# A change to a kernel

A Trainium2 kernel in raw Bass. Each change is traced through the code before it is run; then its result is given, and at the end why.

## The inputs

From the reference program:

~~~python
D_MODEL = 1024
BATCH = 1
SEQ = 256
DEPTH = 1
CHUNK = 64
CONV_DIM = D_MODEL
CONV_WIDTH = 31
GLA_HEADS = 4
GLA_DK = D_MODEL // 2
GLA_DV = D_MODEL
GLA_HK = GLA_DK // GLA_HEADS
GLA_HV = GLA_DV // GLA_HEADS
GATE_RANK = 16
GATE_TAU = 16.0
N_GROUPS = 8
EXPERTS_PER_GROUP = 8
N_EXPERTS = N_GROUPS * EXPERTS_PER_GROUP
TOP_K = 2
D_EXPERT = D_MODEL // 2
MOE_BLOCK = 128
LN_EPS = 1e-5
RMS_EPS = 1e-6
DEEPNORM_ALPHA = (2.0 * DEPTH) ** 0.25
DEEPNORM_BETA = (8.0 * DEPTH) ** -0.25
IN_SPLITS = (CONV_DIM, CONV_DIM, GLA_DK, GLA_DK, GLA_DV, GLA_DV, GATE_RANK, D_MODEL, D_MODEL)
D_IN_PROJ = sum(IN_SPLITS)
N_BRANCH = 4
BRANCH_W = D_MODEL // N_BRANCH
NEG_BIG = -1e30
LOG_FLOOR = 1e-30
HG_HEADS = 4
HG_DK = 128
HG_DV = BRANCH_W // HG_HEADS
POOL_WINDOWS = (2, 4, 8, 16)
POOL_GROUP = BRANCH_W // len(POOL_WINDOWS)
SA_HEADS = 4
SA_DH = BRANCH_W // SA_HEADS
IDX_HEADS = 8
IDX_DH = 64
TOPK_MAX = 256
Q_BLOCK = 128
N_MEM = 256
MEM_HEADS = 4
N_IN = sum(SPLIT_SIZES)
def setup_inputs(seed=0):
    out = dict(first_inputs(seed))
    for name, value in second_inputs(seed + 1).items():
        if name != "x":
            out[name + "_2"] = value
    return out
def setup_inputs(seed=0):
    import zlib
    import numpy as np
    out = dict(_drawn_inputs(seed))
    spreads = {}
    factors = {'b_in': 2.784,
     'conv_b': 3.034,
     'conv_ln_b': 4.501,
     'b_conv_out': 3.788,
     'b_gate_up': 2.757,
     'gla_norm_g': 2.8,
     'b_router_group': 5.668,
     'b_router_expert': 5.751,
     'norm_mem_2': 4.41}
    for name, (base, spread) in spreads.items():
        noise = np.random.default_rng([zlib.crc32(name.encode()), seed]).standard_normal(out[name].shape)
        drawn = base * np.exp(spread * noise) if base else spread * noise
        out[name] = __import__('jax').numpy.asarray(drawn.astype(out[name].dtype))
    for name, factor in factors.items():
        out[name] = (out[name] * factor).astype(out[name].dtype)
    return out
~~~

## The kernel

This version passes the check below. Parts that the changes do not touch are left out, as marked.

~~~python
from contextlib import ExitStack
import numpy as np
import concourse.bass as bass
from concourse import mybir
F32 = mybir.dt.float32
F32R = mybir.dt.float32r
I32 = mybir.dt.int32
ALU = mybir.AluOpType
ACT = mybir.ActivationFunctionType
AX = mybir.AxisListType.X
P = 128
T = 256
TT = T // P
D = 1024
DT = D // P
# ... lines 16 to 20 left out
GDK, GDV, RANK = 512, 1024, 16
NG, EPG, NE = 8, 8, 64
# ... lines 23 to 40 left out
ALPHA1 = 2.0 ** 0.25
# ... lines 42 to 52 left out
CONST_SIZES = dict(ident=P, after=P, before=P, ones=P, j1024=P, j256=P, j64=P, chunk_of=2,
# ... lines 54 to 66 left out
CON, NCON = columns(CONST_SIZES)
# ... lines 68 to 99 left out
class Banks:
    def __init__(self, sem, name):
        self.full = [sem(f"{name}_full{b}") for b in range(8)]
        self.free = [sem(f"{name}_free{b}") for b in range(8)]
        self.uses, self.place, self.turn = [0] * 8, {}, 0
    def take(self, pe, group):
        b = self.turn % 8
        self.turn += 1
        if self.uses[b]:
            pe.wait_ge(self.free[b], self.uses[b])
        self.uses[b] += 1
        self.place[group] = (b, self.uses[b])
        return b
    def wait_full(self, eng, group):
        b, n = self.place[group]
        eng.wait_ge(self.full[b], n)
        return b
    def wait_read(self, eng, group):
        b, n = self.place[group]
        eng.wait_ge(self.free[b], n)
    def free_of(self, group):
        return self.free[self.place[group][0]]
class Ring:
    def __init__(self, sem, name, slabs, places):
        self.slabs, self.places, self.last_group = slabs, dict(zip(slabs, places)), {}
        self.landed = {s: sem(f"{name}_landed{s}") for s in sorted(set(places))}
        self.count, self.before, last = {}, {}, {}
        for s, place in zip(slabs, places):
            self.before[s] = last.get(place)
            before = self.count[last[place]] if place in last else 0
            self.count[s] = before + 16 * (2 if s.startswith("br") else 0 if s == "a0" else 1)
            last[place] = s
# ... lines 132 to 142 left out
class Line:
    def __init__(self, eng):
        self.eng, self.count = eng, {}
    def done(self, ins, sem):
        ins.then_inc(sem, 1)
        self.count[sem.name] = self.count.get(sem.name, 0) + 1
        self.eng.wait_ge(sem, self.count[sem.name])
    def read(self, ins, banks, group):
        ins.then_inc(banks.free_of(group), 1)
        banks.wait_read(self.eng, group)
# ... lines 153 to 155 left out
           "gate0_0", "gate0_1", "gate2_0", "br02", "gate2_1", "o0", "o1"]
          + [f"ff{i}" for i in range(11)] + [f"dn{i}" for i in range(6)])
IN_SLABS = ["g0", "a1", "g1", "k", "v0", "v1", "q", "r0", "r1", "ga0", "ga1", "gb0", "gb1"]
IN_COLS = dict(a0=O_A, a1=O_A + 512, g0=O_G, g1=O_G + 512, k=O_K, q=O_Q, v0=O_V, v1=O_V + 512,
# ... lines 160 to 166 stand in the diff
    def __init__(self, nc, ctx, d):
        self.nc, self.ctx, self.d = nc, ctx, d
        self.names, self.lines = {}, {}
        sb = lambda name, cols, dt=F32: ctx.enter_context(nc.sbuf_tensor(name, [P, cols], dt))
        with nc.sbuf_tensor("shared", [P, SHARED_COLS], F32) as self.shared:
# ... lines 172 to 179 left out
        self.con = sb("con", NCON)
# ... lines 181 to 188 left out
        self.psum = ctx.enter_context(nc.psum_tensor("psum", [P, 8, 512], F32))
# ... lines 190 to 197 left out
    def line(self, name, eng):
        return self.lines.setdefault(name, Line(eng))
    def A(self, slot, cols=2048, at=0):
        if slot >= 4:
            a = (slot - 4) * 2048 + at
            return self.shared[:, a:a + cols]
        return self.arena[:, slot * 2048 + at:slot * 2048 + at + cols]
    def parts(self, slot, cols=2048, at=0):
# ... lines 206 to 214 left out
    def tiles(self, slot, n, w=T, at=0):
        return self.A(slot, n * w, at).rearrange("p (k t) -> p k t", k=n)
    def c(self, name):
        a, n = CON[name]
        return self.con[:, a:a + n]
# ... lines 220 to 222 left out
    def v(self, name, i=0, n=1):
        a = VEC[name][0] + i
        return self.vec[:, a:a + n]
# ... lines 226 to 231 left out
    def gain(self, name):
        place = dict(b_out=(self.arena, 2 * 2048 + D), ln1_g=(self.arena, 3 * 2048), ln1_b=(self.arena, 3 * 2048 + D),
                     ln2_g=(self.rowbuf, 0), ln2_b=(self.rowbuf, D), n_mix_post=(self.arena, 3 * 2048),
                     n_ffn_pre=(self.arena, 3 * 2048 + D), n_ffn_post=(self.rowbuf, 0))
        buf, at = place[name]
        return buf[:, at:at + D]
    def load_gain(self, sp, name):
        sp.dma_start(self.gain(name), self.d["gains"][GAINS.index(name)]).then_inc(self.sem("gains_in"), 16)
    def wait_gain(self, eng, name):
        eng.wait_ge(self.sem("gains_in"), 16 * (GAINS.index(name) + 1))
    def w_gate_up(self):
        return self.rowbuf[0:RANK + 1, 0:GDK]
    def f_low(self, rows=RANK):
# ... lines 245 to 255 left out
def pe_group(K, pe, banks, group, weights, acts, out=(slice(0, P), slice(0, T)), bias=None):
# ... lines 257 to 263 left out
    m.then_inc(banks.full[b], 1)
def ps_cols(K, b, n):
    return K.psum[:, b, 0:n]
def keep_clocked(K, pe, banks, group, n):
# ... lines 268 to 270 left out
    m.then_inc(banks.full[b], 1)
    pe.drain().then_inc(banks.free[b], 1)
def pe_slab_tiles(K, pe, banks, ring, slab, groups, acts, first=0, last=True):
# ... lines 274 to 279 left out
def pe_mean_by_tile(K, pe, banks, group, x, sem):
# ... lines 281 to 284 left out
    m.then_inc(banks.full[b], 1)
def turn_rows(K, pe, banks, name, rows, t, halves=(0, 1)):
    for half in halves:
# ... lines 288 to 291 left out
        m.then_inc(banks.full[b], 1)
def turned(K, banks, name, t, half):
    return K.psum[:, banks.place[f"{name}{t}_{half}"][0], :].rearrange("p (k t) -> p k t", k=4)
def act_squares(K, line, out, x, wanted, sem):
    for m in range(DT):
        line.eng.wait_ge(K.sem(wanted), m + 1)
        line.done(line.eng.activation(out[:, m, :], x[:, m, :], ACT.Square), K.sem(sem))
def act_affine(K, line, out, x, gain, shift, wanted, sem):
    for m in range(DT):
        line.eng.wait_ge(K.sem(wanted), m + 1)
        line.done(line.eng.activation(out[:, m, :], x[:, m, :], ACT.Identity, bias=K.v(shift, m), scale=K.v(gain, m)),
                  K.sem(sem))
def dve_centre(K, line, banks, group, x, sem):
    b = banks.wait_full(line.eng, group)
    for m in range(DT):
        ins = line.eng.tensor_tensor(x[:, m, :], x[:, m, :], K.psum[:, b, 0:T], ALU.subtract)
        if m < DT - 1:
            line.done(ins, K.sem(sem))
        else:
            line.read(ins, banks, group)
            line.eng.sem_inc(K.sem(sem), 1)
# ... lines 313 to 316 left out
def act_std(K, line, banks, group, out, eps):
    b = banks.wait_full(line.eng, group)
    line.read(line.eng.activation(out, K.psum[:, b, 0:T], ACT.Sqrt, bias=K.c(eps)), banks, group)
def dve_rstd(K, line, banks, group, out):
    banks.wait_read(line.eng, group)
    line.done(line.eng.reciprocal(out, out), K.sem("dve_steps"))
# ... lines 323 to 327 left out
class InSplit:
# ... lines 329 to 332 left out
        self.K = K
# ... lines 334 to 344 left out
    def wait_read(self, eng, n):
        slab, i = self.SLABS[n // 4], n % 4
        if slab not in self.ROWS:
            name = slab[:-1] if slab[-1] in "01" else slab
            self.K.banks1.wait_full(eng, f"{name}{i + (4 if slab[-1] == '1' else 0)}")
        elif i == 3:
            self.K.banks1.wait_full(eng, f"{slab}_{TT - 1}")
        else:
            eng.wait_ge(self.K.sem("rows_read"), 3 * self.ROWS.index(slab) + i + 1)
    def high(self, L, n):
# ... lines 355 to 357 left out
        L.done(L.eng.activation(self.part(n, 0), src, ACT.Copy), self.K.sem("in_high"))
# ... lines 359 to 365 left out
class EndSplit:
    UNITS, CONV = 16, 8
    READ, FIRST = 3 * len(InSplit.ROWS), 4 * len(InSplit.SLABS)
    def __init__(self, K):
        self.K = K
# ... lines 371 to 378 left out
        K, i = self.K, n % 4
# ... lines 380 to 386 left out
    def high(self, L, n):
        K, B = self.K, self.K.banks1
# ... lines 389 to 397 left out
        L.done(L.eng.activation(self.part(n, 0), src, ACT.Copy), K.sem("in_high"))
    def low(self, L, n):
        K = self.K
# ... lines 401 to 403 left out
def block1_pe(K, pe):
    B, R, S = K.banks1, K.ring1, K.sem
    x = K.tiles(0, DT)
    tiles = lambda name, a, n: [f"{name}{m}" for m in range(a, a + n)]
# ... lines 408 to 414 left out
    for m in range(4):
# ... lines 416 to 421 left out
        ins.then_inc(B.full[b], 1)
    R.last_group["a0"] = "a3"
    split = InSplit(K)
    def slab_tiles(slab, name, a, some=range(4)):
        for m in some:
# ... lines 427 to 432 left out
            ins.then_inc(B.full[b], 1)
# ... lines 434 to 440 left out
    def rows(slab, name, bias):
# ... lines 442 to 445 left out
        for i in range(4):
# ... lines 447 to 449 left out
            for t in range(TT):
# ... lines 451 to 453 left out
                if i == 3:
                    ins.then_inc(B.full[banks[t]], 1)
# ... lines 456 to 463 left out
    rows("v0", "v0", row("b_v", 0, 512))
    rows("v1", "v1", row("b_v", 512, 512))
# ... lines 466 to 468 left out
    b = B.take(pe, "chunk_sum")
    for h in range(GH):
        for t in range(TT):
            o = K.psum[:, b, h * NC + 2 * t:h * NC + 2 * t + 2]
            m = pe.matmul(o, la[:, t, h * P:(h + 1) * P], K.c("chunk_of"), start=True, stop=True)
    m.then_inc(B.full[b], 1)
    slab_tiles("q", "q", 0)
    pe.wait_ge(S("keys_decayed"), 1)
    for c in range(NC):
        t, r = c // 2, slice(CHUNK * (c % 2), CHUNK * (c % 2) + CHUNK)
        for pair in range(2):
            b = B.take(pe, f"kv{c}_{pair}")
            for h in (2 * pair, 2 * pair + 1):
                m = pe.matmul(K.psum[:, b, 256 * (h % 2):256 * (h % 2) + 256], kdec[r, t, h * P:(h + 1) * P],
                              v[r, t, 256 * h:256 * h + 256], start=True, stop=True)
            m.then_inc(B.full[b], 1)
# ... lines 485 to 489 left out
        b = B.take(pe, f"o{c}")
        for h in range(GH):
            for half in range(2):
                m = pe.matmul(K.psum[:, b, (2 * h + half) * CHUNK:(2 * h + half + 1) * CHUNK],
                              state[:, h, half * P:(half + 1) * P], q[:, h, c * CHUNK:(c + 1) * CHUNK],
                              start=True, stop=True)
        m.then_inc(B.full[b], 1)
# ... lines 497 to 499 left out
    b = B.take(pe, "o_ms")
    for t in range(TT):
        for h in range(GH):
            c = t * GH + h
            for i in range(2):
                m = pe.matmul(K.psum[:, b, c:c + 1], sq[:, 2 * h + i, t * P:(t + 1) * P], K.c("j256")[:, 0:1],
                              start=(i == 0), stop=(i == 1))
    m.then_inc(B.full[b], 1)
    slab_tiles("ga0", "ga", 0, range(2, 4))
    pe.wait_ge(S("o_rstd"), 1)
    for pair in range(2):
        b = B.take(pe, f"o_rstd{pair}")
        for h in (2 * pair, 2 * pair + 1):
            for t in range(TT):
                c = 256 * (h % 2) + t * P
                m = pe.matmul(K.psum[:, b, c:c + P], K.stat("o_rstd", t * GH + h).to_broadcast([P, P]), K.c("ident"),
                              start=True, stop=True)
        m.then_inc(B.full[b], 1)
# ... lines 518 to 522 left out
    y = K.tiles(7, DT)
    pe_slab_tiles(K, pe, B, R, "go0", tiles("go", 0, 4), y)
    pe.wait_ge(S("gla_conv"), GLA_CONV["conv_sum"])
    pe_group(K, pe, B, "conv_mean", [K.c("j1024")], [K.A(1, T)])
    pe_slab_tiles(K, pe, B, R, "go1", tiles("go", 4, 2), y, last=False)
# ... lines 528 to 533 stand in the diff
        pe.wait_ge(S("in_low"), end.FIRST + n + 1)
        w = end.part(n, 0), end.part(n, 1)
        for j in range(DT):
            if n == 0:
                pe.wait_ge(S("x_low"), DT + j + 1)
            ins = three_passes(pe, K.psum[:, b, 0:T], [p[:, j, :] for p in w], [p[:, j, :] for p in end.cu], j == 0,
                               j == DT - 1)
# ... lines 541 to 547 stand in the diff
        b = B.take(pe, group) if i == 0 else B.place[group][0]
        pe.wait_ge(S("in_low"), end.FIRST + n + 1)
        w = end.part(n, 0), end.part(n, 1)
        for j in range(2):
# ... lines 552 to 554 left out
            ins = three_passes(pe, K.psum[:, b, :], [p[:, k, t * P:(t + 1) * P] for p in end.m8], [p[:, j, :] for p in w],
                               k == 0, k == DT - 1)
        if i == 3:
            ins.then_inc(B.full[b], 1)
        return ins
    def turn(t, half):
        B.wait_read(pe, f"wo{t}_{half}")
        turn_rows(K, pe, B, "turn_x", rows, t, (half,))
    def logits(t, half):
        group = f"logits{t}"
# ... lines 565 to 571 stand in the diff
    for i in range(4):
        project(0, 0, i)
        ins = project(1, 0, i)
        if i < 3:
            ins.then_inc(S("rows_read"), 1)
        else:
            pe.drain().then_inc(S("rows_read"), 1)
# ... lines 579 to 587 stand in the diff
        turn(0, half)
    for i in (2, 3):
        project(1, 1, i)
    pe.drain().then_inc(S("moe_read3"), FREED)
    turn(1, 0)
    logits(0, 0)
    logits(0, 1)
    turn(1, 1)
    logits(1, 0)
    logits(1, 1)
    b = B.take(pe, "mem_ms")
    for k in range(DT):
        if k % 4 == 0:
            pe.wait_ge(S("mem_squares"), k // 4 + 1)
        m = pe.matmul(K.psum[:, b, 0:T], K.c("j1024"), K.tiles(2, DT)[:, k, :], start=(k == 0), stop=(k == DT - 1))
    m.then_inc(B.full[b], 1)
def block1_act(K, act):
    B, S, L = K.banks1, K.sem, K.line("act", act)
    ps = K.psum
    sg = K.tiles(4, DT)
    def evac(group, out, func, bias=0.0, scale=1.0, rows=slice(0, P), cols=slice(0, T)):
        b = B.wait_full(act, group)
        L.read(act.activation(out, ps[rows, b, cols], func, bias=bias, scale=scale), B, group)
    split, x = InSplit(K), K.tiles(0, DT)
    for m in range(DT):
        if m % 4 == 0:
            act.wait_ge(S(f"x_in{m // 4}"), 16)
        L.done(act.activation(split.x[0][:, m, :], x[:, m, :], ACT.Copy), S("x_high"))
# ... lines 616 to 618 left out
    def softplus():
        for t in range(TT):
            evac(f"z_{t}", logit[:, t, :], ACT.Copy, cols=slice(0, 512))
# ... lines 622 to 624 left out
        L.done(act.activation(flat, flat, ACT.Exp, scale=-1.0), S("soft_steps"))
        L.done(act.activation(flat, flat, ACT.Ln, bias=1.0), S("soft"))
    def outputs(slab, i):
        if slab in ("g0", "g1"):
# ... lines 629 to 631 left out
            evac(f"g{m}", sg[:, m, :], ACT.Sigmoid, bias=K.v("b_g", m))
        elif slab == "k":
            if i == 0:
                act.wait_ge(S("ones_row"), 1)
                evac("f", K.f_low(), ACT.Identity, bias=K.vec[0:RANK, VEC["b_f"][0]:VEC["b_f"][0] + 1],
                     rows=slice(0, RANK))
            if i == 3:
                for t in range(TT):
                    evac(f"k_{t}", k[:, t, :], ACT.Copy, cols=slice(0, 512))
        elif slab == "q":
            if i == 0:
                act.wait_ge(S("q_bias"), 1)
            evac(f"q{i}", q[:, i, :], ACT.Identity, bias=K.q_bias()[:, i:i + 1], scale=float(P) ** -0.5)
        elif slab in ("v0", "v1"):
# ... lines 646 to 648 left out
            if i == 3:
                for t in range(TT):
                    evac(f"v{n}_{t}", v[:, t, 512 * n:512 * n + 512], ACT.Copy, cols=slice(0, 512))
        elif slab in ("r0", "r1"):
            m = i + 4 * int(slab[1])
            evac(f"r{m}", K.tiles(7, DT)[:, m, :], ACT.Silu, bias=K.v("b_r", m))
        elif slab in ("ga0", "ga1"):
            m = i + 4 * int(slab[2])
            evac(f"ga{m}", K.tiles(8, DT)[:, m, :], ACT.Sigmoid, bias=K.v("b_ga", m))
    kdec, o = K.tiles(10, TT, GDK, TT * GDK), K.tiles(4, DT)
    def later():
        for t in range(TT):
            evac(f"later_{t}", kdec[:, t, :], ACT.Exp, scale=1.0 / 16.0, cols=slice(0, 512))
        evac("chunk_sum", K.chunk_decay(), ACT.Exp, scale=1.0 / 16.0, cols=slice(0, GH * NC))
    for n in range(split.units + split.BUFS):
        if n < split.units:
            split.high(L, n)
        done = n - split.BUFS
# ... lines 667 to 672 left out
        elif slab in ("r0", "r1") and i % 2:
            c = 2 * int(slab[1]) + i // 2
            evac(f"o{c}", o[:, :, c * CHUNK:(c + 1) * CHUNK], ACT.Copy, cols=slice(0, 512))
            if c == NC - 1:
                L.done(act.activation(K.A(10), K.A(4), ACT.Square), S("o_squares"))
        elif slab == "ga0" and i == 1:
            b = B.wait_full(act, "o_ms")
            L.read(act.activation(K.stat("o_rstd", 0, TT * GH), ps[:, b, 0:TT * GH], ACT.Sqrt, bias=K.c("rms_eps")),
                   B, "o_ms")
    for m in range(DT):
        evac(f"gb{m}", K.tiles(9, DT)[:, m, :], ACT.Sigmoid, bias=K.v("b_gb", m))
# ... lines 684 to 689 stand in the diff
        L.done(act.activation(K.A(1, 1024, 1024 * half), K.A(3, 1024, 1024 * half), ACT.Square), S("conv_squares"))
    act_std(K, L, B, "conv_var", K.rstd(0), "ln_eps")
    act.preload_act_table(ACT.Silu)
    for m in range(DT):
        act.wait_ge(S("conv_normed"), m + 1)
        L.done(act.activation(K.tiles(4, DT)[:, m, :], K.tiles(3, DT)[:, m, :], ACT.Silu,
                              bias=K.v("cln_b", m), scale=K.v("cln_g", m)), S("conv_act"))
# ... lines 697 to 702 stand in the diff
        if m + 4 < 10:
            end.high(L, m + 4)
        act.wait_ge(S("merged1"), m + 1)
        L.done(act.activation(end.m8[0][:, m, :], K.tiles(2, DT)[:, m, :], ACT.Copy), S("x_high"))
    for n in range(10, EndSplit.UNITS):
        end.high(L, n)
    x1 = K.tiles(0, DT)
# ... lines 710 to 712 left out
    def turned_rows(t, half):
        g = f"turn_x{t}_{half}"
        B.wait_full(act, g)
        L.read(act.activation(x1[:, 4 * half:4 * half + 4, t * P:(t + 1) * P], turned(K, B, "turn_x", t, half), ACT.Copy),
               B, g)
    def mem_squares(half):
        cols = slice(1024 * half, 1024 * half + 1024)
# ... lines 720 to 731 left out
def block1_dve(K, dve):
    B, S, L = K.banks1, K.sem, K.line("dve", dve)
    ps = K.psum
    u = upad(K)
    L.done(dve.memset(K.f_low(RANK + 1), 1.0), S("ones_row"))
    L.done(dve.memset(u[:, :, 0:PAD], 0.0), S("dve_steps"))
# ... lines 738 to 745 left out
    taps, tap, after, turn = S("taps"), [0] * DT, [0] * DT, [0]
    def some_taps(tiles, n):
        for _ in range(n):
# ... lines 749 to 755 left out
            else:
                dve.wait_ge(taps, after[m])
                ins = dve.scalar_tensor_tensor(conv[:, m, :], u[:, m, w:w + T], cw[:, m, w:w + 1], conv[:, m, :],
# ... lines 759 to 762 left out
    def gate(m):
        b = B.wait_full(dve, f"a{m}")
        B.wait_read(dve, f"g{m}")
        L.read(dve.scalar_tensor_tensor(u[:, m, PAD:PAD + T], ps[:, b, 0:T], K.v("b_a", m), sg[:, m, :],
# ... lines 767 to 779 left out
    def next_state(c):
        if c == 0:
            B.wait_read(dve, "chunk_sum")
        for h in range(GH):
# ... lines 784 to 788 left out
            else:
                B.wait_full(dve, f"o{c - 1}")
                ins = dve.scalar_tensor_tensor(state[:, h, :], state[:, h, :], dec[:, h, c:c + 1], kv,
# ... lines 792 to 812 left out
        done = n - split.BUFS
# ... lines 814 to 841 left out
    def add(out, a, b):
        L.done(dve.tensor_tensor(out, a, b, ALU.add), S("dve_steps"))
# ... lines 844 to 848 left out
    def gate_gla(m):
        b = B.wait_full(dve, f"go{m}")
        B.wait_read(dve, f"gb{m}")
        L.read(dve.tensor_tensor(gb[:, m, :], ps[:, b, 0:T], gb[:, m, :], ALU.mult), B, f"go{m}")
    def gate_conv(m):
        b = B.wait_full(dve, f"co{m}")
        B.wait_read(dve, f"ga{m}")
        L.read(dve.scalar_tensor_tensor(ga[:, m, :], ps[:, b, 0:T], K.v("b_co", m), ga[:, m, :], ALU.add, ALU.mult),
               B, f"co{m}")
        L.done(dve.tensor_tensor(m8[:, m, :], ga[:, m, :], gb[:, m, :], ALU.add), S("merged1"))
    x1, W, V, end = K.tiles(1, TT, D), router_views(K), moe_views(K), EndSplit(K)
# ... lines 860 to 863 left out
    def act_parts(m):
# ... lines 865 to 867 left out
        else:
            L.done(dve.tensor_copy(end.cu[0][:, m, :], cu[:, m, :]), S("dve_steps"))
# ... lines 870 to 877 left out
    L.read(dve.tensor_tensor(conv[:, 4:DT, :], conv[:, 4:DT, :], mean, ALU.subtract), B, "conv_mean")
# ... lines 879 to 897 left out
    lows(1, 2)
    for m in (4, 5):
        gate_gla(m)
    lows(2, 4)
# ... lines 902 to 922 stand in the diff
        L.done(dve.bn_aggr(K.stat("mean_var", 2 * t, 2), K.stat("bn", 12 * t, 12)), S("ln1_stats"))
    def logit_shift(t):
        dve.wait_ge(S("row_sd"), ROW_SD["ln1"] + t + 1)
        L.done(dve.reciprocal(K.stat("rstd", t), K.stat("sd", t)), S("dve_steps"))
        L.done(dve.tensor_scalar(K.stat("part", t), K.stat("mean_var", 2 * t), K.stat("rstd", t), -1.0, ALU.mult, ALU.mult),
               S("dve_steps"))
        L.done(dve.scalar_tensor_tensor(W.logits[:, t, :], W.router_const[:, 0:NG + NE], K.stat("part", t),
                                        W.router_const[:, NG + NE:], ALU.mult, ALU.add), S("dve_steps"))
    def centred(t):
        B.wait_full(dve, f"turn_x{t}_1")
        L.done(dve.scalar_tensor_tensor(x1[:, t, :], x1[:, t, :], K.stat("mean_var", 2 * t), K.gain("ln1_g"),
                                        ALU.subtract, ALU.mult), S("dve_steps"))
    def logits(t):
        b = B.wait_full(dve, f"logits{t}")
        L.read(dve.scalar_tensor_tensor(W.logits[:, t, :], ps[:, b, 0:NG + NE], K.stat("rstd", t), W.logits[:, t, :],
                                        ALU.mult, ALU.add), B, f"logits{t}")
    add_out(0, 0)
    lows(15, 16)
# ... lines 941 to 948 stand in the diff
    add_out(1, 1)
    gathered(1)
    logits(0)
    centred(1)
    logit_shift(1)
    logits(1)
def scaled_rows(K, L, t):
    x1 = K.tiles(1, TT, D)
    L.done(L.eng.scalar_tensor_tensor(x1[:, t, :], x1[:, t, :], K.stat("rstd", t), K.gain("ln1_b"), ALU.mult, ALU.add),
           K.sem("x1"))
def block1_sp(K, sp):
    S, R, d = K.sem, K.ring1, K.d
# ... lines 961 to 965 left out
        cols = slice(1024 * half, 1024 * half + 1024)
# ... lines 967 to 979 left out
        before = R.before[slab]
        if before in InSplit.SLABS:
# ... lines 982 to 991 left out
    sp.dma_start(moe_views(K).w_router, d["w_router"].rearrange("(k p) n -> p k n", p=P)).then_inc(S("router_in"), 16)
    sp.dma_start(K.A(5, NG + NE, 1610)[32:33, :], d["rows"][:, ROW["b_rt"][0]:NROW]).then_inc(S("router_in"), 16)
# ... lines 994 to 996 left out
    K.load_gain(sp, "b_out")
# ... lines 998 to 1002 left out
    sp.dma_start(K.tiles(1, TT, D), d["x_rows"].rearrange("(t p) n -> p t n", p=P)).then_inc(S("x_rows_in"), 16)
    load("wo1")
    sp.wait_ge(S("conv_act"), DT)
    for name in ("ln1_g", "ln1_b"):
        K.load_gain(sp, name)
def load_params(K, eng):
    S, d = K.sem, K.d
    eng.dma_start(K.vec[:, :], d["vecs"]).then_inc(S("params_in"), 16)
    eng.dma_start(K.con[:, :], d["consts"]).then_inc(S("params_in"), 16)
    eng.dma_start(K.rowbuf[32:33, 0:NROW], d["rows"]).then_inc(S("params_in"), 16)
# ... lines 1013 to 1022 left out
def moe_views(K):
    class V:
        x = K.tiles(0, DT)
        x_rows = K.tiles(1, TT, D)
        total = K.tiles(2, TT, D)
        picked = K.tiles(3, DT, P)
        sel = K.tiles(3, TT, P, 1024)
        wsel = K.tiles(3, TT, P, 1280)
        wsel_t = K.A(3, T, 1536)
        hidden = K.A(4, DE)
        hidden_t = K.tiles(4, ET, P, DE)
        y = K.A(4, D, 1024)
        w_router = K.tiles(5, DT, NG + NE)
        place = K.tiles(5, TT, NE, 576)
        weight = K.tiles(5, TT, NE, 704)
        chosen = K.tiles(5, TT, NE, 832)
    return V
# ... lines 1040 to 1042 left out
        self.K = K
# ... lines 1044 to 1053 left out
        K = self.K
# ... lines 1055 to 1070 left out
def moe_pe(K, pe):
    S, ps, B = K.sem, K.psum, K.banks1
    V = moe_views(K)
# ... lines 1074 to 1082 left out
    def quad(pair, half, first=False):
        n = pair * PAIR + half
        pe.wait_ge(S("sel_built"), n * 4 + 2)
        if first and half == 0:
            pe.wait_ge(S("x1"), TT)
# ... lines 1088 to 1176 left out
def moe_act(K, act):
    S, ps, B, L = K.sem, K.psum, K.banks1, K.line("act", act)
    V = moe_views(K)
    W = router_views(K)
    act.wait_ge(S("group_below"), 1)
    for t in range(TT):
        L.done(act.activation(W.gexp[:, t, :], W.logits[:, t, 0:NG], ACT.Exp, bias=W.group_max[:, t:t + 1],
# ... lines 1184 to 1192 left out
    act.wait_ge(S("x1"), TT)
    L.done(act.activation(K.A(2), K.A(1), ACT.Copy, scale=ALPHA1), S("total_ready"))
    act.wait_ge(S("over"), 1)
    L.done(act.activation(W.over, W.over, ACT.Copy, accum_out=W.count), S("rounds_counted"))
    ring, bound = MoeRing(K), act.alloc_register("act_rounds")
    last_of = lambda half, name: ring.index(half, name, CUTS - 1)
    def quad(pair, half):
        n = pair * PAIR + half
        act.wait_ge(S("picked"), n * 2 + 2)
        act.activation(K.A(3, 512, 512), ps[:, MOE_BANK["pick"][1], :], ACT.Copy).then_inc(S("picked_act"), 1)
# ... lines 1203 to 1208 left out
        act.activation(V.wsel_t, ps[:, MOE_BANK["turn_sel"], 0:T], ACT.Copy).then_inc(S("sel_saved"), 1)
        act.wait_ge(S("h_turned"), n + 1)
        act.activation(K.A(4, DE, DE), ps[:, MOE_BANK["turn_h"], :], ACT.Copy).then_inc(S("h_saved"), 1)
        ring.wait_passed(act, pair, last_of(half, "w2"))
        act.activation(K.A(4, 512, 1536), ps[:, MOE_BANK["down"][1], :], ACT.Copy).then_inc(S("y_act"), 1)
    with act.Fori(0, bound) as r:
# ... lines 1215 to 1218 left out
        act.activation(K.A(5, TT * NE, 576), K.A(5, TT * NE, 576), ACT.Copy, bias=-float(SLOTS)).then_inc(S("round_moved"), 1)
    x2, scratch, u_rows = K.tiles(0, TT, D), K.tiles(4, TT, D), K.tiles(3, TT, D)
# ... lines 1221 to 1224 left out
    L.done(act.activation(scratch[:, 1, :], y1, ACT.Copy, accum_out=K.stat("squares", 2)), S("row_sums"))
    L.done(act.activation(neg_mean, K.stat("squares", 2), ACT.Copy, scale=-1.0 / D), S("row_sums"))
# ... lines 1227 to 1229 left out
    L.done(act.activation(K.stat("sd", 1), squares, ACT.Sqrt, bias=K.c("ln_eps"), scale=1.0 / D), S("row_sd"))
    for t in range(TT):
        act.wait_ge(S("x2"), t + 1)
        L.done(act.activation(scratch[:, t, :], x2[:, t, :], ACT.Square, accum_out=K.stat("squares", t)), S("row_squares"))
        L.done(act.activation(K.stat("sd", t), K.stat("squares", t), ACT.Sqrt, bias=K.c("rms_eps"), scale=1.0 / D),
               S("row_sd"))
        if t == 0:
            act.wait_ge(S("pre_rstd"), 1)
            L.done(act.activation(u_rows[:, 0, :], x2[:, 0, :], ACT.Copy, scale=K.stat("rstd", 0)), S("u_rows0"))
# ... lines 1239 to 1246 stand in the diff
        gwork = K.tiles(5, TT, NG, 1140)
        shut = K.tiles(5, TT, NG, 1156)
        masked = K.tiles(5, TT, NE, 1172)
        top8 = K.tiles(5, TT, 8, 1300)
        expert8 = K.tiles(5, TT, 8, 1316)
        expert_max = K.A(5, TT, 1332)
        work = K.tiles(5, TT, NE, 1334)
        eexp = K.tiles(5, TT, NE, 1462)
        sums = K.A(5, TT, 1590)
        most = K.A(5, 1, 1592)
        over = K.A(5, ROUNDS, 1594)
# ... lines 1258 to 1265 stand in the diff
    p, a = ap.shape
    return ap.unsqueeze(2).to_broadcast([p, a, n])
def moe_dve(K, dve):
    S, ps, B, L = K.sem, K.psum, K.banks1, K.line("dve", dve)
    V, W = moe_views(K), router_views(K)
    step = S("dve_steps")
# ... lines 1272 to 1275 left out
    groups = W.logits[:, :, 0:NG]
    peak(W.group8[:, :, 0], groups)
    ts(W.group_max, W.group8[:, :, 0], -1.0, None, ALU.mult)
    dve.sem_inc(S("group_below"), 1)
    for t in range(TT):
        L.done(dve.match_replace(W.gwork[:, t, :], W.group8[:, t, :], groups[:, t, :], NO_VALUE), step)
    ts(W.shut, W.gwork, 0.5 * NO_VALUE, -BIG, ALU.is_lt, ALU.mult)
    by_group = lambda a: a.rearrange("p t (g e) -> p t g e", g=NG)
    tt(by_group(W.masked), by_group(W.logits[:, :, NG:]), W.shut.unsqueeze(3).to_broadcast([P, TT, NG, EPG]), ALU.add)
# ... lines 1285 to 1288 left out
    L.done(dve.tensor_copy(W.expert8[:, :, 0:2], W.top8[:, :, 0:2]), step)
    for t in range(TT):
        L.done(dve.match_replace(W.work[:, t, :], W.expert8[:, t, :], W.masked[:, t, :], NO_VALUE), step)
    ts(V.chosen, W.work, 0.5 * NO_VALUE, None, ALU.is_gt)
    dve.sem_inc(S("chosen"), 1)
    scaled_rows(K, L, 1)
    for t in range(TT):
        b = B.wait_full(dve, f"before{t}")
        L.read(dve.scalar_tensor_tensor(V.place[:, t, :], ps[:, b, 0:NE], 1.0, V.chosen[:, t, :], ALU.add, ALU.mult),
               B, f"before{t}")
    b = B.wait_full(dve, "chose")
    L.read(dve.tensor_reduce(W.most, ps[:, b, 0:NE], AX, ALU.max), B, "chose")
# ... lines 1301 to 1303 left out
    def quad(pair, r, q, half):
# ... lines 1305 to 1308 left out
        for t in range(TT):
            dve.tensor_tensor(by_slot(V.sel[:, t, :]), wide(K.c("slot_iota"), QUAD),
                              last(V.place[:, t, bass.ds(first, QUAD)], SLOTS), ALU.is_equal).then_inc(S("sel_built"), 1)
        dve.wait_ge(S("sel_built"), n * 4 + 2)
        dve.wait_ge(S("weighted"), 1)
        for t in range(TT):
            dve.tensor_tensor(by_slot(V.wsel[:, t, :]), by_slot(V.sel[:, t, :]),
                              last(V.weight[:, t, bass.ds(first, QUAD)], SLOTS), ALU.mult).then_inc(S("sel_built"), 1)
# ... lines 1317 to 1338 left out
    total, x2, u_rows = V.total, K.tiles(0, TT, D), K.tiles(3, TT, D)
# ... lines 1340 to 1343 left out
    def centred(t, mean, op):
        L.done(dve.scalar_tensor_tensor(x2[:, t, :], total[:, t, :], mean, K.gain("ln2_g"), op, ALU.mult), step)
# ... lines 1346 to 1348 left out
    def scaled(t):
        L.done(dve.scalar_tensor_tensor(x2[:, t, :], x2[:, t, :], K.stat("rstd", t), K.gain("ln2_b"),
# ... lines 1351 to 1353 left out
    scaled(0)
    dve.wait_ge(S("row_sums"), 2)
    centred(1, K.stat("squares", 3), ALU.add)
    inverse(1, "ln2", step)
    inverse(0, "pre", S("pre_rstd"))
# ... lines 1359 to 1386 stand in the diff
    pool.wait_ge(S("group_exp"), TT)
    pool.wait_ge(S("expert_exp"), 2 * TT)
    L.done(pool.tensor_tensor(W.sums, W.sums, W.gsum, ALU.mult), step)
    L.done(pool.tensor_scalar(W.group_max, K.c("ones")[:, 0:TT], -1.0, None, ALU.mult), step)
    def inverse(out, a, error):
        L.done(pool.tensor_tensor(out, a, W.group_max[:, 0:1].to_broadcast(list(a.shape)), ALU.pow), step)
# ... lines 1393 to 1398 left out
    L.done(pool.tensor_tensor(V.weight, W.eexp, last(W.gsum, NE), ALU.mult), S("weighted"))
# ... lines 1400 to 1410 left out
def moe_load(K, sp, i, first, pair, start=False, final=False):
    S, d, ring = K.sem, K.d, MoeRing(K)
# ... lines 1413 to 1431 left out
def moe_sp(K, sp):
    S, ring = K.sem, MoeRing(K)
# ... lines 1434 to 1443 left out
    for t in range(TT):
        K.banks1.wait_full(sp, f"logits{t}")
# ... lines 1446 to 1495 left out
class MidSplit:
# ... lines 1497 to 1505 left out
        self.K = K
# ... lines 1507 to 1516 left out
    def high(self, L, n):
# ... lines 1518 to 1521 left out
        L.done(L.eng.activation(self.part(n, 0), src, ACT.Copy), self.K.sem("mid_high"))
# ... lines 1523 to 1531 left out
class Split:
    def __init__(self, K):
        self.K = K
# ... lines 1535 to 1545 left out
        K, R = self.K, self.K.ring2
# ... lines 1547 to 1553 left out
    def high(self, L, n):
        K, B, before = self.K, self.K.banks2, n - PART_BUFS
# ... lines 1556 to 1560 left out
        L.done(L.eng.activation(self.shaped(n, 0), src, ACT.Copy), K.sem("unit_high"))
    def low(self, L, n):
        K = self.K
# ... lines 1564 to 1567 left out
def second_pe(K, pe):
    B, R, S, ps = K.banks2, K.ring2, K.sem, K.psum
    V = Views2(K)
# ... lines 1571 to 1588 left out
    for m in range(4):
# ... lines 1590 to 1594 left out
        ins.then_inc(B.full[b], 1)
# ... lines 1596 to 1598 left out
    def split_tiles(slab, some=range(4)):
        for n in mid.of(slab):
# ... lines 1601 to 1611 left out
            if second or not paired:
                m.then_inc(B.full[b], 1)
        R.last_group[slab] = group
    split_tiles("z1")
    def rows(w, name, c, n):
# ... lines 1617 to 1619 left out
    def level(i):
# ... lines 1621 to 1623 left out
        for t in range(TT):
# ... lines 1625 to 1628 left out
            m.then_inc(B.full[b], 1)
    def scores(name, h, q, keys):
# ... lines 1631 to 1634 left out
        m.then_inc(B.full[b], 1)
    def turn_probs(name, h):
# ... lines 1637 to 1642 left out
        m.then_inc(B.full[b], 1)
# ... lines 1644 to 1650 left out
    def branch(i, y, slab, place):
        w = K.slab(R.wait_landed(pe, slab), 4)
        for pair in range(PAIRS):
# ... lines 1654 to 1658 left out
            ins.then_inc(B.full[b], 1)
# ... lines 1660 to 1665 left out
    for t in range(TT):
# ... lines 1667 to 1670 left out
        m.then_inc(B.full[b], 1)
# ... lines 1672 to 1713 left out
    for t in range(TT):
# ... lines 1715 to 1717 left out
        m.then_inc(B.full[b], 1)
# ... lines 1719 to 1723 left out
    for c in range(NC - 1):
# ... lines 1725 to 1729 left out
        m.then_inc(B.full[b], 1)
# ... lines 1731 to 1735 left out
    for h in range(HH):
# ... lines 1737 to 1745 left out
        m.then_inc(B.full[b], 1)
# ... lines 1747 to 1774 left out
    for t in range(TT):
# ... lines 1776 to 1780 left out
        m.then_inc(B.full[b], 1)
# ... lines 1782 to 1786 left out
    for t in range(TT):
# ... lines 1788 to 1791 left out
        m.then_inc(B.full[b], 1)
# ... lines 1793 to 1799 left out
    for n in range(UNITS_UP):
# ... lines 1801 to 1810 left out
        m.then_inc(B.full[b], 1)
    down = {(t, half): B.take(pe, f"dn{t}_{half}") for t in range(TT) for half in range(2)}
    def down_tile(f, t, halves=(0, 1)):
        n = UNITS_UP + f
        for half in halves:
# ... lines 1816 to 1818 left out
            if f == FT - 1:
                ins.then_inc(B.full[down[t, half]], 1)
# ... lines 1821 to 1830 left out
def second_act(K, act):
    B, S, ps, L = K.banks2, K.sem, K.psum, K.line("act", act)
    V = Views2(K)
    def evac(group, out, func=ACT.Copy, bias=0.0, scale=1.0, rows=slice(0, P), cols=slice(0, T), sem=None):
        b = B.wait_full(act, group)
        L.read(act.activation(out, ps[rows, b, cols], func, bias=bias, scale=scale), B, group)
# ... lines 1837 to 1861 left out
        L.done(act.activation(keys, keys, ACT.Exp, scale=-1.0), S("level_exp"))
# ... lines 1863 to 1935 left out
    for g in range(4):
        r = slice(64 * (g % 2), 64 * (g % 2) + 64)
        evac(f"pool{g}", V.yb[r, g // 2, :], scale=K.vec[r, VEC["pool_s"][0] + g // 2:VEC["pool_s"][0] + g // 2 + 1],
             rows=r)
# ... lines 1940 to 1997 left out
    def mix_sd(t):
        row_squares(t, 0)
        act.wait_ge(S("row_part"), t + 1)
        L.done(act.activation(K.stat("sd", t), K.stat("squares", 2 * t + 1), ACT.Sqrt, bias=K.stat("part", t),
                              scale=1.0 / D), S("row_sd"))
# ... lines 2003 to 2035 left out
    for t in range(TT):
# ... lines 2037 to 2041 left out
        L.done(act.activation(K.stat("sd", t), K.stat("squares", 2 * t + 1), ACT.Sqrt, bias=K.stat("part", t),
                              scale=1.0 / D), S("row_sd"))
IDX_SCALE = 64 ** -0.5
def second_dve(K, dve):
    B, S, ps, L = K.banks2, K.sem, K.psum, K.line("dve", dve)
    V = Views2(K)
    step = S("dve_steps")
# ... lines 2049 to 2179 left out
    def add_level(n):
        mask = K.c2("level")[:, n * P:(n + 1) * P]
        for t in range(TT):
# ... lines 2183 to 2186 left out
            if n == LEVEL_ORDER[0]:
                ins = dve.tensor_tensor(part, score, wide(mask, HH), ALU.mult)
# ... lines 2189 to 2231 left out
    for c in range(NC - 1):
        b = B.wait_full(dve, f"hkv{c}")
        for h in range(HH):
# ... lines 2235 to 2238 left out
            else:
                ins = dve.scalar_tensor_tensor(out, V.state[:, c - 1, h, :], whole[:, h, c, CHUNK - 1:CHUNK], kv,
# ... lines 2241 to 2285 left out
        cols = slice(512 * s, 512 * s + 512)
# ... lines 2287 to 2337 left out
    for t in range(TT):
# ... lines 2339 to 2345 left out
        dve.wait_ge(S("row_sd"), ROW_SD["last"] + t + 1)
# ... lines 2347 to 2351 left out
    S, R, B, d = K.sem, K.ring2, K.banks2, K.d
# ... lines 2353 to 2412 left out
def host_arrays(inputs):
# ... lines 2414 to 2418 left out
    packed = dict(b_a=col(b[O_A:O_A + D]), b_g=col(b[O_G:O_G + D]), b_q=col(b[O_Q:O_Q + GDK]),
# ... lines 2420 to 2425 left out
                  ln1_gain=col(a["ln1_g"]), ln1_shift=col(a["ln1_b"]))
    gains = dict(b_out=a["b_out"], ln1_g=a["ln1_g"], ln1_b=a["ln1_b"], ln2_g=a["ln2_g"], ln2_b=a["ln2_b"], n_mix_post=a["norm_mix_post_2"], n_ffn_pre=a["norm_ffn_pre_2"],
                 n_ffn_post=a["norm_ffn_post_2"])
    assert all(packed[n].shape[1] == m for n, m in VEC_SIZES.items())
    con, con2 = constants()
    out = {
        "x": by_partition(a["x"][0].T), "x_rows": a["x"][0], "mem": np.ascontiguousarray(a["mem_2"][0].T),
        "vecs": np.ascontiguousarray(np.concatenate([packed[n] for n in VEC_SIZES], 1)),
        "rows": np.concatenate([b[O_K:O_K + GDK], b[O_V:O_V + GDV],
                                a["b_router_group"][0], a["b_router_expert"][0]])[None, :],
        "w_gate_up": np.concatenate([a["w_gate_up"][0], a["b_gate_up"]], 0),
        "w_router": np.concatenate([a["w_router_group"][0], a["w_router_expert"][0]], 1),
        "consts": con, "consts2": con2,
        "gains": np.stack([np.broadcast_to(gains[n].reshape(1, D), (P, D)) for n in GAINS]),
    }
    for n in ("w1", "w3", "w2"):
# ... lines 2442 to 2444 left out
        if n == "w2":
            by_cut = out[n].reshape(NQ, CUTS, P, SLAB_COLS)
            pieces = by_cut[:, CUTS - 1].reshape(NQ, P, QUAD, 2, 2, D // 2).transpose(0, 1, 4, 3, 2, 5)
# ... lines 2448 to 2466 left out
INPUTS = ("x", "x_rows", "mem", "vecs", "rows", "gains", "consts", "consts2", "w_router", "w_in", "w_in_first", "w_in_f", "w_conv_out", "w_gate_up", "w_gla_out",
          "w_out", "w1", "w3", "w2", "w_in_2", "w_rows_2", "w_gate_2", "w_branch_2", "w_out_2", "pool_w_2", "w_mem_kv_2",
          "w_ffn_gate_up_2", "w_ffn_down_2")
def two_blocks(nc, d, out):
    with ExitStack() as ctx:
        K = Chip(nc, ctx, d)
# ... lines 2473 to 2483 left out
        @block.vector
        def _(dve):
            block1_dve(K, dve)
            moe_dve(K, dve)
# ... lines 2488 to 2494 stand in the diff
            block1_sp(K, sp)
            moe_sp(K, sp)
            second_sp(K, sp)
            for t in range(TT):
                for half in range(2):
                    cols = slice(512 * half, 512 * half + 512)
                    sp.wait_ge(K.sem("out"), 2 * t + half + 1)
                    sp.dma_start(out[t * P:(t + 1) * P, cols], K.tiles(1, TT, D)[:, t, cols]).then_inc(K.sem("stored"), 16)
            sp.wait_ge(K.sem("stored"), 64)
def kernel(**inputs):
# ... lines 2505 to 2510 left out
    out = nc.dram_tensor("out_0", (T, D), F32, kind="ExternalOutput").ap()
# ... lines 2512 to 2514 left out
~~~

## The check

Each version is built for the chip and then run in the instruction-level simulator with its race detector on. The run must end, and the outputs must be finite and agree with the reference within bounds. A version can fail by a data race, a semaphore race, a deadlock, NaN or inf, wrong values, a read of memory that it has not written, or a refusal by the build. The simulator fills memory that was never written with NaN and refuses most reads of bytes that still belong to an earlier tile.

## Change 1, to the kernel above

~~~diff
--- before.py
+++ after.py
@@ -160,7 +160,6 @@
                r0=O_R, r1=O_R + 512, ga0=O_GA, ga1=O_GA + 512, gb0=O_GB, gb1=O_GB + 512)
 HIGHS = 1
 PLACES2 = ([2, 3, 0, 2, 3, 0, 2, 3, 0, 2, 3, 0, 2, 3, 2, 3, 0, 2, 0] + [(3, HIGHS, 2, 0)[i % 4] for i in range(17)])
-SUMS_MADE, ROWS_ADDED = 3, 3 + TT
 GLA_CONV = dict(gla_in=1, conv_sum=2, conv_centred=3, squares_sum=5)
 HGRN_END = dict(att_done=1, end_below=2, keys_end=3)
 class Chip:
@@ -528,6 +527,16 @@
     pe.wait_ge(S("gla_conv"), GLA_CONV["squares_sum"])
     pe_group(K, pe, B, "conv_var", [K.c("j1024")], [K.A(1, T)])
     pe_slab_tiles(K, pe, B, R, "go1", tiles("go", 6, 2), y, first=2)
+    W, V, rows = router_views(K), moe_views(K), K.tiles(1, TT, D)
+    b = B.take(pe, "router_const")
+    pe.wait_ge(S("router_scaled"), DT)
+    for k in range(DT):
+        pe.matmul(K.psum[:, b, 0:NG + NE], K.c("ones"), W.scaled[:, k, :], start=(k == 0), stop=(k == DT - 1))
+    shift = K.psum[:, b, NG + NE:2 * (NG + NE)]
+    for k in range(DT):
+        pe.matmul(shift, K.v("ln1_shift", k).to_broadcast([P, P]), V.w_router[:, k, :], start=(k == 0), stop=False)
+    pe.matmul(shift, K.con[32:33, CON["ones"][0]:CON["ones"][0] + P], K.A(5, NG + NE, 1610)[32:33, :], start=False,
+              stop=True).then_inc(B.full[b], 1)
     end = EndSplit(K)
     for n in range(EndSplit.CONV):
         b = B.take(pe, f"co{n}")
@@ -541,7 +550,6 @@
         ins.then_inc(B.full[b], 1)
     for i in (1, 2):
         pe.drain().then_inc(S(f"moe_read{i}"), FREED)
-    W, V, rows = router_views(K), moe_views(K), K.tiles(1, TT, D)
     def project(t, s, i):
         n = EndSplit.CONV + 4 * s + i
         group = f"wo{t}_{s}"
@@ -565,7 +573,7 @@
         b = B.place[group][0] if half else B.take(pe, group)
         B.wait_read(pe, f"turn_x{t}_{half}")
         for k in range(4 * half, 4 * half + 4):
-            m = pe.matmul(ps_cols(K, b, NG + NE), V.x[:, k, t * P:(t + 1) * P], V.w_router[:, k, :], start=(k == 0),
+            m = pe.matmul(ps_cols(K, b, NG + NE), V.x[:, k, t * P:(t + 1) * P], W.scaled[:, k, :], start=(k == 0),
                           stop=(k == DT - 1))
         if half:
             m.then_inc(B.full[b], 1)
@@ -579,9 +587,6 @@
     R.last_group["wo0"], R.last_group["wo1"] = "wo1_0", "wo1_1"
     for i in range(4):
         project(0, 1, i)
-    pe.wait_ge(S("sums_rows"), SUMS_MADE)
-    b = B.take(pe, "router_const")
-    pe.matmul(ps_cols(K, b, 2 * (NG + NE)), K.c("ones"), W.column_sums, start=True, stop=True).then_inc(B.full[b], 1)
     for i in range(2):
         project(1, 1, i)
     for half in range(2):
@@ -684,6 +689,10 @@
     end = EndSplit(K)
     for n in (0, 1):
         end.high(L, n)
+    W, V = router_views(K), moe_views(K)
+    act.wait_ge(S("router_in"), 32)
+    for k in range(DT):
+        L.done(act.activation(W.scaled[:, k, :], V.w_router[:, k, :], ACT.Copy, scale=K.v("ln1_gain", k)), S("router_scaled"))
     act.preload_act_table(ACT.Sqrt)
     for half in range(2):
         act.wait_ge(S("gla_conv"), GLA_CONV["conv_centred"] + half)
@@ -697,6 +706,7 @@
         if m % 2:
             L.done(act.activation(end.cu[0][:, m, :], K.tiles(4, DT)[:, m, :], ACT.Copy), S("x_high"))
     act.preload_act_table(ACT.Sqrt)
+    evac("router_const", W.router_const, ACT.Copy, cols=slice(0, 2 * (NG + NE)))
     for n in (2, 3):
         end.high(L, n)
     for m in range(DT):
@@ -902,21 +912,25 @@
     for m in (6, 7):
         gate_gla(m)
     for m in range(DT):
-        if m == 4:
-            dve.wait_ge(S("sums_rows"), ROWS_ADDED)
         gate_conv(m)
         if m + 4 < 10:
             lows(m + 4, m + 5)
         if m:
             merged_low(m - 1)
-    K.wait_gain(dve, "ln1_b")
+        if m == 3:
+            dve.wait_ge(S("x_rows_in"), 16)
+            K.wait_gain(dve, "ln1_b")
+            for t in range(TT):
+                L.done(dve.scalar_tensor_tensor(x1[:, t, :], x1[:, t, :], ALPHA1, K.gain("b_out"), ALU.mult, ALU.add),
+                       S("dve_steps"))
+            for a in (W.group8, W.expert8):
+                L.done(dve.memset(a, NO_VALUE), S("dve_steps"))
     merged_low(DT - 1)
     lows(10, 15)
     def add_out(t, s):
         cols = slice(512 * s, 512 * s + 512)
         g = f"wo{t}_{s}"
         b = B.wait_full(dve, g)
-        dve.wait_ge(S("sums_rows"), ROWS_ADDED + 2)
         L.read(dve.tensor_tensor(x1[:, t, cols], ps[:, b, :], x1[:, t, cols], ALU.add), B, g)
         L.done(dve.bn_stats(K.stat("bn", 12 * t + 6 * s, 6), x1[:, t, cols]), S("dve_steps"))
     def gathered(t):
@@ -941,8 +955,7 @@
     add_out(1, 0)
     add_out(0, 1)
     gathered(0)
-    b = B.wait_full(dve, "router_const")
-    L.read(dve.tensor_copy(W.router_const, ps[:, b, 0:2 * (NG + NE)]), B, "router_const")
+    B.wait_read(dve, "router_const")
     logit_shift(0)
     centred(0)
     scaled_rows(K, L, 0)
@@ -1239,8 +1252,8 @@
 NO_VALUE = 3e38
 def router_views(K):
     class W:
-        logits = K.tiles(5, TT, NG + NE, 960)
-        group8 = K.tiles(5, TT, 8, 1104)
+        logits = K.tiles(5, TT, NG + NE, 1756)
+        group8 = K.tiles(5, TT, 8, 1900)
         group_max = K.A(5, TT, 1120)
         gexp = K.tiles(5, TT, NG, 1122)
         gsum = K.A(5, TT, 1138)
@@ -1258,8 +1271,6 @@
         count = K.A(5, 1, 1602)
         top2_exp = K.tiles(5, TT, 2, 1604)
         scaled = K.tiles(5, DT, NG + NE, 576)
-        column_sums = K.A(5, 2 * (NG + NE), 1152)
-        partial = K.tiles(5, 4, NG + NE, 1756)
         router_const = K.A(5, 2 * (NG + NE), 1334)
     return W
 def last(ap, n):
@@ -1359,28 +1370,6 @@
     scaled(1)
     inverse(1, "pre", step)
     L.done(dve.tensor_scalar(u_rows[:, 1, :], x2[:, 1, :], K.stat("rstd", 1), None, ALU.mult), S("u_rows1"))
-def block1_pool(K, pool):
-    S, W, V, L = K.sem, router_views(K), moe_views(K), K.line("pool", pool)
-    step, x1 = S("pool_steps"), K.tiles(1, TT, D)
-    pool.wait_ge(S("router_in"), 32)
-    def column_sums(name, scaled, out):
-        gain = last(K.v(name, 0, DT), NG + NE)
-        L.done(pool.tensor_tensor(scaled, V.w_router, gain, ALU.mult), step)
-        s = W.partial
-        L.done(pool.tensor_tensor(s[:, 0:4, :], scaled[:, 0:4, :], scaled[:, 4:DT, :], ALU.add), step)
-        L.done(pool.tensor_tensor(s[:, 0:2, :], s[:, 0:2, :], s[:, 2:4, :], ALU.add), step)
-        L.done(pool.tensor_tensor(out, s[:, 0, :], s[:, 1, :], ALU.add), S("sums_rows"))
-    column_sums("ln1_shift", W.scaled, W.column_sums[:, NG + NE:])
-    b_rt = W.column_sums[32:33, NG + NE:]
-    L.done(pool.tensor_tensor(b_rt, b_rt, K.A(5, NG + NE, 1610)[32:33, :], ALU.add), S("sums_rows"))
-    column_sums("ln1_gain", V.w_router, W.column_sums[:, 0:NG + NE])
-    pool.wait_ge(S("x_rows_in"), 16)
-    L.done(pool.tensor_scalar(K.A(1), K.A(1), ALPHA1, None, ALU.mult), step)
-    K.wait_gain(pool, "b_out")
-    for t in range(TT):
-        L.done(pool.tensor_tensor(x1[:, t, :], x1[:, t, :], K.gain("b_out"), ALU.add), S("sums_rows"))
-    for a in (W.group8, W.expert8):
-        L.done(pool.memset(a, NO_VALUE), S("sums_rows"))
 def moe_pool(K, pool):
     S, B, W, L = K.sem, K.banks1, router_views(K), K.line("pool", pool)
     step, V = S("pool_steps"), moe_views(K)
@@ -2488,7 +2477,6 @@
             second_dve(K, dve)
         @block.gpsimd
         def _(pool):
-            block1_pool(K, pool)
             moe_pool(K, pool)
         @block.sync
         def _(sp):
~~~

### Trace

1. The hunks, in order.
   - The constants SUMS_MADE and ROWS_ADDED go.
   - block1_pe takes bank "router_const" after go6/go7. It waits `router_scaled` 8 and issues 8 + 9 matmuls into columns 0:72 and 72:144.
   - The later `W, V, rows` definition goes.
   - The logits matmuls read W.scaled instead of V.w_router.
   - The old router_const take and its `sums_rows` wait go.
   - block1_act waits `router_in` 32, writes W.scaled in 8 pieces, and later evacuates router_const.
   - block1_dve does the x1 scaling, the b_out add and two memsets at m == 3, with waits on `x_rows_in` and gain ln1_b. The `sums_rows` waits go, and its copy of router_const becomes wait_read.
   - router_views moves logits to 1756 and group8 to 1900, and drops column_sums and partial.
   - block1_pool and its call go.

2. Slot 5 columns. w_router is 0..576, and scaled is 576 + 8*72 = 576..1152. expert8 is 1316..1332, router_const 1334..1478, and the bias row 1610..1682 on partition 32. logits is 1756..1900 and group8 1900..1916, below 2048. Is anything live overwritten? At the old place, 960..1104, logit_shift(0) would have hit scaled while PE still needed it for logits(1); the new offset avoids that. The old group8 at 1104 also lay in scaled, and it moved too. group_max (1120), gexp (1122) and gwork (1140) still lie inside scaled. `peak` and the group_max `ts` run in moe_dve, after dve has waited full for logits0 and logits1, the last readers of scaled. W.work at 1334 covers router_const, but it is written after logit_shift(1). No overlap is live.

3. Arithmetic. The old code scaled V.w_router in place by ln1_gain, and logits used it. Now scaled[:, k, :] = w_router * v("ln1_gain", k), and logits read scaled. Columns 0:72 are ones.T @ scaled, the sum of gain*w on every row. Columns 72:144 take lhsT = shift broadcast to [P,P], so row m gets the sum over p of shift[p]*w[p,n], with w unscaled. Before, the shift sum also preceded the in-place scaling. The last matmul adds a one-row product: con[32:33] ones (1x128) by the bias row (1x72), both starting at partition 32, a legal row start. The values match the old column sums plus bias.

4. PSUM bits. The first group has start at k=0 and closes at k=7. The second group's start clears the whole bank's bits, not its data. Does the first group lose anything? The Trainium skill's PSUM page says only a later accumulating matmul of the first group would overwrite, and none follows. In the second group, start is at k=0 and the rest use False over the same 72 columns, so they add. The final increment sits on the last matmul, and the page on TensorE states that matmuls complete in program order.

5. Bank rotation. Call go0's bank 0: go0..go3 are 0..3, conv_mean 4, go4 5, go5 6, conv_var 7, go6 0, go7 1. router_const is then 2, co0 3, co1 4, co2 5, co3 6, co4 7, co5 0, co6 1, co7 2. router_const waits for go2 to be freed, and co7 waits for router_const to be freed. Next wo0_0 3, wo1_0 4, wo0_1 5, wo1_1 6. Before, co7 was 1, wo0_0 2, wo1_0 3, wo0_1 4, router_const 5, wo1_1 6. The position from wo1_1 on is the same, and use counts per bank agree from there, so the fixed MOE_BANK numbering is not displaced.

6. Is there a cycle through the evacuation? Act drains router_const after the Silu loop and before high(2), high(3). The PE matmul needs go2's bank, router_scaled 8 and go7 done. router_scaled comes on act before conv_squares, so before conv_var. Dve does gate_gla(4), (5) before lows(2, 4), and neither needs units 2 or 3. co2 needs high(2), which follows the evacuation, but router_const is issued before co0. co7's take needs the evacuation, which needs nothing from co7. No cycle among these.

7. Who wrote the operands? w_router and the bias row come by two DMAs of 16 on router_in, and act waits the full 32. PE inherits that by `router_scaled` 8. router_const in SBUF is written by act after the same wait. The old pool code wrote slot 5 (scaled, column sums, partial) on the same condition. Sp's waits ahead of the router DMA are left out. A new edge exists: act's conv_squares now follow router_in. If sp waited there for something after conv_var, a hang would follow. The printed sp lines put router, b_out and x_rows ahead of `sp.wait_ge(S("conv_act"), DT)`, so that printed wait does not close a loop. The hidden ones stay unseen.

8. Dve at m == 3. b_out's gain is arena slot 2, columns 1024..2047. Act reads the merged result at K.tiles(2, DT)[:, m, :], so m = 4 starts at 1024. Does gate_conv(4) destroy b_out before use? The block runs after gate_conv(3) and before gate_conv(4), and each add is followed by its L.done wait, so b_out is consumed first. The old `if m == 4` wait guarded the same point.

9. Deadlock by `wait_gain(dve, "ln1_b")` moved earlier? ln1_b comes after load("wo1") and conv_act 8. conv_act is complete before act's router_const evacuation. wo1 may wait for a conv slab's last group, at latest co7. For co7, unit 7 needs act high(7) and dve lows(7, 8). Act issues high(7) at m = 3, before it waits merged1 4. Dve issues lows(7, 8) at m = 3, before the new wait. co7's bank is freed by act's evacuation, co5 and co6 need gate_gla(6), (7), already done. So PE reaches co7 without dve passing the wait. The actual predecessor of wo1 is left out.

10. Gains and rows. The wait is 16 times (index of ln1_b + 1), which covers b_out, loaded earlier. x_rows_in 16 is the full count. x1*ALPHA1 + b_out in one scalar_tensor_tensor equals the two pool steps. add_out runs later on the same engine after the L.done waits, so dropping `sums_rows` 7 there loses no order.

11. `B.wait_read(dve, "router_const")` waits free[2] at router_const's use number. The later co7 release raises it further, but PE took co7 only after the earlier release, so the increments are ordered. Dve has already consumed co7. logit_shift(0) thus reads router_const after act's write completed.

12. Legality. ACT Copy with a [P,1] scale is a scale pointer operand on ScalarE, which takes such pointers. The ScalarE page of the Trainium skill has copy as filler in every table set, so its place before preload Sqrt is harmless. The memsets of group8 and expert8 now run on dve, before `peak` and the expert copies on dve. Every wait on `sums_rows` in the printed lines is removed along with its producer. moe_pool shares the line "pool", whose counts start from zero along with its semaphore, so pool_steps stays consistent.

13. Weighing. No printed line gives a fault. The riskiest new access is b_out and x1 at m == 3, closed by lows(7, 8) preceding the wait and gate_conv(4) following the adds. The remaining risk is the unseen sp order ahead of router_in, where a hang would be the form. The forecast is a pass.

Verdict before the run: it passes the check (chance of passing: 84 in 100).

### Result

The version passed the check.

## Why change 1 passed

A near version failed with a data race:

~~~text
RaceCondition: Single-core race (core 0)
READ(shared) without proper synchronization with prior op WRITE(shared) which is DVE instruction #433, but this READ is only synchronized with DVE instructions through #430.
[cut]
~~~

From that version to this one:

~~~diff
--- before.py
+++ after.py
@@ -1253,6 +1253,6 @@
 def router_views(K):
     class W:
-        logits = K.tiles(5, TT, NG + NE, 960)
-        group8 = K.tiles(5, TT, 8, 1104)
+        logits = K.tiles(5, TT, NG + NE, 1756)
+        group8 = K.tiles(5, TT, 8, 1900)
         group_max = K.A(5, TT, 1120)
         gexp = K.tiles(5, TT, NG, 1122)
~~~

The likeliest place to break was column space in slot 5. `scaled = K.tiles(5, DT, NG + NE, 576)` spans 576 to 1152, and PE now reads it in every logits matmul, up to `logits(1, 1)`.

Meanwhile `logit_shift(0)` writes `W.logits[:, 0, :]` before DVE has waited for logits1. `logits = K.tiles(5, TT, NG + NE, 1756)` puts both row tiles at 1756 to 1900, clear of `scaled`.

The near version had logits at 960: t = 0 filled 960 to 1032, inside pieces k = 5 (936 to 1008) and k = 6 (1008 to 1080), which `logits(1, 1)` reads. Its message reports a READ of `shared` unordered with DVE write #433, ordered only through #430. It names no reader. Likely the write is the last of the three in `logit_shift(0)` and the reader a PE logits matmul.

Its group8 at 1104 to 1120 also lay in piece k = 7, so the memset of `NO_VALUE` would have spoiled weights (not run separately).

In the kernel before the change, 960 was safe: PE read `V.w_router`, and `scaled` was Pool scratch, finished before the `router_const` matmul that DVE waited for.

The rule comes from the code's offsets and the message: bytes one engine still reads may not be rewritten by another without a wait.

On a chip. No chip run of this version is shown, and a pass in the simulator leaves that open.

The trace in hindsight. Step 2 decided it: it computed 576 to 1152 for `scaled` and saw that logits at 960 "would have hit scaled while PE still needed it for logits(1)", which fits the near version's message. It also saw that group8 had to move. Step 2 has two small slips, neither of which changes its conclusion: gwork (1140 to 1156) runs 4 columns past `scaled`, and W.work (1334 to 1462) covers only the first 128 of router_const's 144 columns, the last 16 lying under eexp. Step 13, however, ranked b_out and x1 at m == 3 as the riskiest access, above the placement that the near version's race points to. Steps 7 and 9 rested partly on left-out sp waits; the pass settles that those waits form no deadlock in the simulator. The bank order recounted in step 5 (router_const 2, co7 2, wo1_1 6) holds.

To carry over. When a change makes a former scratch view a matmul operand, list every view whose columns overlap it and check that each writer waits for the operand's last read.
